# A change to a kernel

A Trainium2 kernel in raw Bass. Each change is traced through the code before it is run; then its result is given, and at the end why.

## The inputs

From the reference program:

~~~python
D_MODEL = 1024
BATCH = 1
SEQ = 256
DEPTH = 1
CHUNK = 64
Q_BLOCK = 128
SB_HEAD_DIM = 64
SB_HEADS = D_MODEL // 128
SB_WIDTH = SB_HEADS * SB_HEAD_DIM
SSM_WIDTH = D_MODEL // 2
SSM_GROUP = 16
SSM_GROUPS = SSM_WIDTH // SSM_GROUP
SSM_STATE = 64
N_MEM = 256
XA_HEADS = 4
XA_HEAD_DIM = D_MODEL // XA_HEADS
D_FF = 11 * D_MODEL // 4
CONV_WIDTH = 3
RMS_EPS = 1e-6
IN_WIDTH = 3 * SB_WIDTH + SSM_WIDTH + 2 * D_MODEL
DEPTH_2 = 2
GRID_W = 64
CTX_LEN = 256
N_MIXERS = 2
N_HEADS = 8
HEAD_DIM = D_MODEL // N_HEADS
N_GROUPS = 4
EXPERTS_PER_GROUP = 8
N_EXPERTS = N_GROUPS * EXPERTS_PER_GROUP
TOP_K = 2
D_EXPERT = D_MODEL // 2
MOE_BLOCK = 128
N_MOD = 6
EPS = 1e-6
_drawn_inputs = setup_inputs
def setup_inputs(seed=0):
    out = dict(first_inputs(seed))
    for name, value in second_inputs(seed + 1).items():
        if name != "x":
            out[name + "_2"] = value
    return out
def setup_inputs(seed=0):
    import zlib
    import numpy as np
    out = dict(_drawn_inputs(seed))
    spreads = {}
    factors = {'b_gate': 8.0,
     'ssm_a_re': 8.0,
     'ssm_b_re': 3.762,
     'ssm_b_im': 3.493,
     'ssm_c_re': 3.444,
     'ssm_c_im': 3.526,
     'ssm_b_glu': 8.0,
     'ffn_conv_b': 6.322,
     'ctx_2': 3.96,
     'c_ctx_2': 5.771,
     'ada_b_2': 2.747,
     'norm_mix_2': 3.159,
     'norm_ffn_2': 3.941,
     'onorm_a_2': 8.0}
    for name, (base, spread) in spreads.items():
        noise = np.random.default_rng([zlib.crc32(name.encode()), seed]).standard_normal(out[name].shape)
        drawn = base * np.exp(spread * noise) if base else spread * noise
        out[name] = jnp.asarray(drawn.astype(out[name].dtype))
    for name, factor in factors.items():
        out[name] = (out[name] * factor).astype(out[name].dtype)
    return out
~~~

## The kernel

This version passes the check below. Parts that the changes do not touch are left out, as marked.

~~~python
from contextlib import ExitStack
import concourse.bass as bass
from concourse import mybir
from concourse.alu_op_type import AluOpType as ALU
F32 = mybir.dt.float32
U32 = mybir.dt.uint32
I32 = mybir.dt.int32
ACT = mybir.ActivationFunctionType
AX = mybir.AxisListType
P = 128
T = 256
TT = T // P
D = 1024
KC = D // P
# ... lines 15 to 27 left out
FC = D_FF // P
NH = 8
N_EXP, N_GRP, E_GRP = 32, 4, 8
# ... lines 31 to 41 left out
    def __init__(self, sem, step=1):
        self.sem, self.step, self.count, self.base = sem, step, 0, 0
    def tick(self):
        self.count += self.step
        return self.step
    def at(self, k):
        return self.base + self.step * k
class Kit:
    def __init__(self, nc, ctx, io):
        self.nc, self.ctx, self.io = nc, ctx, io
# ... lines 52 to 56 left out
        self.slot, self.before, self.first_expert_tile = [], [], {}
# ... lines 58 to 65 left out
    def sb(self, name, shape, dt=F32, ctx=None):
        return (ctx or self.ctx).enter_context(self.nc.sbuf_tensor(self.unique(name), shape, dt))
    def ps(self, name, shape, ctx, dt=F32):
        return ctx.enter_context(self.nc.psum_tensor(self.unique(name), shape, dt))
    def counter(self, name, step=1):
        name = SHARED.get(name, name)
        if name not in self.counters:
            self.counters[name] = Counter(self.ctx.enter_context(self.nc.semaphore(name)), step)
        return self.counters[name]
# ... lines 75 to 94 left out
    def issue(self, sp, done, until=None):
        while self.issued < (len(self.tiles) if until is None else until):
            g = self.issued
            slot, before = self.slot[g], self.before[g]
            if before >= done or self.ring[slot] is None:
                break
            if before >= 0:
                sp.wait_ge(self.products.sem, self.done_at[before])
            for off, shape, src in self.tiles[g]:
                dst = self.ring[slot][:, off:off + shape[0] * shape[1]]
                if len(src.shape) == 3:
                    dst = dst.rearrange("p (a n) -> p a n", a=shape[0])
                sp.dma_start(dst, src).then_inc(self.landed[slot], 16)
            self.issued += 1
# ... lines 109 to 113 left out
    def col(self, name, i=0):
        return self.params[:, self.cols[name] + i:self.cols[name] + i + 1]
def rows_of(w, c0, n):
    return w.rearrange("(k p) n -> p k n", p=P)[:, :, c0:c0 + n]
def queue_columns(K, w, n_total, n=512):
    for c in range(0, n_total, n):
        K.queue((0, (w.shape[0] // P, n), rows_of(w, c, n)))
def vector_rows(K):
# ... lines 122 to 124 left out
    for n in ("norm_mix_pre", "norm_mix_post", "norm_xa_pre", "norm_xa_post", "norm_mem",
# ... lines 126 to 143 left out
def stage_setup(K):
    nc, io = K.nc, K.io
    rows = vector_rows(K)
    n_rows = sum(a.shape[0] for _, a in rows)
    n_tiles = -(-n_rows // P)
    K.cols, pieces, at = {}, [], 0
    for name, a in rows:
        K.cols[name] = at
        done = 0
        while done < a.shape[0]:
            n = min(a.shape[0] - done, P - at % P)
            pieces.append((at // P, at % P, n, a[done:done + n]))
            done, at = done + n, at + n
    K.params = K.sb("params", [P, n_tiles * P])
    K.ident = K.sb("ident", [P, P])
    K.ones = K.sb("ones", [P, P])
    K.incl = K.sb("incl", [P, 2, P])
    K.after = K.sb("after", [P, P])
    K.xT = K.sb("xT", [P, KC, T])
    K.hT = K.sb("hT", [P, KC, T])
    K.rstd = K.sb("rstd", [P, T])
    K.epsb = K.sb("epsb", [P, 1])
    K.mods = [K.sb(f"mods{l}", [P, 2, 6 * KC]) for l in range(2)]
# ... lines 167 to 176 stand in the diff
        def _(sp):
            sp.dma_start(x_rows[:, :, :], io["x"][0].rearrange("(a p) d -> p a d", p=P)).then_inc(x_loads.sem, x_loads.tick())
            for t, r, n, a in pieces[:n_sync]:
# ... lines 180 to 191 stand in the diff
            pool.memset(K.ident[:, :], 0.0).then_inc(made.sem, made.tick())
            pool.memset(K.ones[:, :], 1.0).then_inc(made.sem, made.tick())
            pool.memset(K.epsb[:, :], EPS).then_inc(made.sem, made.tick())
            pool.wait_ge(made.sem, made.at(4))
            pool.affine_select(out=K.ident[:, :], in_=K.ident[:, :], compare_op=ALU.not_equal, fill=1.0,
                                       base=0, pattern=[[-1, P]], channel_multiplier=1).then_inc(made.sem, made.tick())
            pool.affine_select(out=K.incl[:, 0, :], in_=K.ones[:, :], compare_op=ALU.is_ge, fill=0.0,
                                       base=0, pattern=[[1, P]], channel_multiplier=-1).then_inc(made.sem, made.tick())
            pool.affine_select(out=K.incl[:, 1, :], in_=K.ones[:, :], compare_op=ALU.is_ge, fill=0.0,
                                       base=0, pattern=[[-1, P]], channel_multiplier=1).then_inc(made.sem, made.tick())
            pool.affine_select(out=K.after[:, :], in_=K.ones[:, :], compare_op=ALU.is_gt, fill=0.0,
                                       base=0, pattern=[[-1, P]], channel_multiplier=1).then_inc(made.sem, made.tick())
        quads = TT * KC // 4
        @block.tensor
        def _(pe):
            pe.wait_ge(made.sem, made.at(5))
            pe.wait_ge(x_loads.sem, x_loads.at(1))
            for q in range(quads + -(-n_tiles // 4)):
                if q >= 2:
                    pe.wait_ge(moved.sem, moved.at(q - 1))
                if q == quads:
                    pe.wait_ge(loads.sem, loads.at(len(pieces)))
                n = 4 if q < quads else min(4, n_tiles - 4 * (q - quads))
                for j in range(n):
                    if q < quads:
                        a, c = divmod(4 * q + j, KC)
                        src = x_rows[:, a, c * P:(c + 1) * P]
                    else:
# ... lines 220 to 228 stand in the diff
                    a, c = divmod(4 * q, KC)
                    dst = K.xT[:, c:c + 4, a * P:(a + 1) * P]
# ... lines 231 to 236 stand in the diff
    def load(self, eng, dram):
        landed = self.K.counter("rows_landed", 16)
        eng.dma_start(self.rows, dram.rearrange("(a p) d -> p a d", p=P)).then_inc(landed.sem, landed.tick())
    def begin(self, st):
        K = self.K
        self.landed, self.turned, self.moved = K.counter("rows_landed", 16), K.counter("rows_turned"), K.counter("rows_moved")
        self.squared, self.summed, self.rooted, self.normed = (K.counter(n) for n in (
            "norm_squared", "norm_summed", "norm_rooted", "norm_scaled"))
        self.ps = K.ps("rows_ps", [P, 2, 512], st)
    def turn(self, pe):
        pe.wait_ge(self.landed.sem, self.landed.count)
        for q in range(TT * KC // 4):
            if q >= 2:
                pe.wait_ge(self.moved.sem, self.moved.at(q - 1))
            for j in range(4):
                a, c = divmod(4 * q + j, KC)
                mm = pe.transpose(self.ps[:, q % 2, j * P:(j + 1) * P], self.rows[:, a, c * P:(c + 1) * P], self.K.ident[:, :])
            mm.then_inc(self.turned.sem, self.turned.tick())
    def sum(self, pe):
        for c in range(KC):
            if c % 4 == 0:
                pe.wait_ge(self.squared.sem, self.squared.at(c // 4 + 1))
            mm = pe.matmul(self.ps[:, 0, 0:T], self.K.ones[:, :], self.dst[:, c, :], start=c == 0, stop=c == KC - 1)
        mm.then_inc(self.summed.sem, self.summed.tick())
    def square(self, act):
        act.wait_ge(self.moved.sem, self.moved.at(4))
        for i in range(2):
            act.activation(self.dst[:, 4 * i:4 * i + 4, :], self.raw[:, 4 * i:4 * i + 4, :], ACT.Square,
                           scale=D ** -0.5).then_inc(self.squared.sem, self.squared.tick())
    def root(self, act):
        act.wait_ge(self.summed.sem, self.summed.at(1))
        act.activation(self.K.rstd[:, :], self.ps[:, 0, 0:T], ACT.Sqrt, bias=self.K.epsb[:, :]).then_inc(self.rooted.sem, self.rooted.tick())
    def shift_rows(self, act):
        for c in range(KC):
            act.wait_ge(self.normed.sem, self.normed.at(c + 1))
            act.activation(self.dst[:, c, :], self.dst[:, c, :], ACT.Identity, bias=self.shift(c))
    def on_dve(self, dve):
        K = self.K
        own = K.own["dve"]
        for q in range(TT * KC // 4):
            dve.wait_ge(self.turned.sem, self.turned.at(q + 1))
            a, c = divmod(4 * q, KC)
            dve.tensor_copy(self.raw[:, c:c + 4, a * P:(a + 1) * P],
                            self.ps[:, q % 2, :].rearrange("p (a n) -> p a n", n=P)).then_inc(self.moved.sem, self.moved.tick())
        dve.wait_ge(self.moved.sem, self.moved.at(4))
        dve.wait_ge(self.rooted.sem, self.rooted.at(1))
        dve.reciprocal(K.rstd[:, :], K.rstd[:, :]).then_inc(own.sem, own.tick())
        dve.wait_ge(own.sem, own.count)
        for c in range(KC):
            dve.scalar_tensor_tensor(out=self.dst[:, c, :], in0=self.raw[:, c, :], scalar=self.gain(c), in1=K.rstd[:, :],
                                     op0=ALU.mult, op1=ALU.mult).then_inc(self.normed.sem, self.normed.tick())
def stage_norm(K, src, dst, gain, shift=None, residual=None, post=None):
    nc = K.nc
    squared, summed, rooted, normed = (K.counter(n) for n in ("norm_squared", "norm_summed", "norm_rooted", "norm_scaled"))
    own = K.own["dve"]
    halves = 2
    with K.stage() as st:
        sq = dst if residual is None and src is not dst else K.sb("norm_sq", [P, KC, T], ctx=st)
        tmp = dst if residual is None else sq
        ss = K.ps("norm_ss", [P, 512], st)
        block = st.enter_context(nc.Block())
        n = KC // halves
        @block.scalar
        def _(act):
            for i in range(halves):
                act.activation(sq[:, i * n:(i + 1) * n, :], src[:, i * n:(i + 1) * n, :], ACT.Square,
                                          scale=D ** -0.5).then_inc(squared.sem, squared.tick())
            act.wait_ge(summed.sem, summed.at(1))
            act.activation(K.rstd[:, :], ss[:, 0:T], ACT.Sqrt, bias=K.epsb[:, :]).then_inc(rooted.sem, rooted.tick())
            if shift is not None:
                for c in range(KC):
                    act.wait_ge(normed.sem, normed.at(c + 1))
                    act.activation(dst[:, c, :], tmp[:, c, :], ACT.Identity, bias=shift(c))
        @block.tensor
        def _(pe):
            for c in range(KC):
                if c % n == 0:
                    pe.wait_ge(squared.sem, squared.at(c // n + 1))
                mm = pe.matmul(ss[:, 0:T], K.ones[:, :], sq[:, c, :], start=c == 0, stop=c == KC - 1)
            mm.then_inc(summed.sem, summed.tick())
        @block.vector
        def _(dve):
            dve.wait_ge(rooted.sem, rooted.at(1))
            dve.reciprocal(K.rstd[:, :], K.rstd[:, :]).then_inc(own.sem, own.tick())
            dve.wait_ge(own.sem, own.count)
            for c in range(KC):
                dve.scalar_tensor_tensor(out=tmp[:, c, :], in0=src[:, c, :], scalar=gain(c), in1=K.rstd[:, :],
                                                   op0=ALU.mult, op1=ALU.mult).then_inc(normed.sem, normed.tick())
        if residual is not None:
            @block.gpsimd
            def _(pool):
                for c in range(KC):
                    pool.wait_ge(normed.sem, normed.at(c + 1))
                    pool.tensor_tensor(dst[:, c, :], tmp[:, c, :], residual[:, c, :], ALU.add)
def stage_renorm(K, y, post, dst, pre, shift=None, fill=None):
    nc = K.nc
    squared, summed, rooted, scaled, normed, added, added_last = (K.counter(n) for n in (
# ... lines 334 to 339 left out
    with K.stage() as st:
        ss = K.ps("norm_ss", [P, 2, 512], st)
        ps = K.ps("linear_ps", [P, 4, 512], st) if fill else None
# ... lines 343 to 345 left out
        def _(act):
# ... lines 347 to 349 left out
            for i in range(2):
                act.activation(dst[:, 4 * i:4 * i + 4, :], y[:, 4 * i:4 * i + 4, :], ACT.Square,
                               scale=D ** -0.5).then_inc(squared.sem, squared.tick())
            act.wait_ge(summed.sem, summed.at(1))
            act.activation(K.rstd[:, :], ss[:, 0, 0:T], ACT.Sqrt, bias=K.epsb[:, :]).then_inc(rooted.sem, rooted.tick())
            for i in range(4):
# ... lines 356 to 360 left out
                act.activation(pair(dst, i), pair(K.xT, i), ACT.Square, scale=D ** -0.5).then_inc(squared.sem, squared.tick())
# ... lines 362 to 364 left out
            act.activation(K.rstd[:, :], ss[:, 1, 0:T], ACT.Sqrt, bias=K.epsb[:, :]).then_inc(rooted.sem, rooted.tick())
# ... lines 366 to 371 left out
        def _(pe):
# ... lines 373 to 380 left out
            for c in range(KC):
                if c % 4 == 0:
                    pe.wait_ge(squared.sem, squared.at(c // 4 + 1))
# ... lines 384 to 387 left out
            for c in range(KC):
                if c % 2 == 0:
                    pe.wait_ge(squared.sem, squared.at(2 + c // 2 + 1))
# ... lines 391 to 395 left out
        def _(dve):
            dve.wait_ge(rooted.sem, rooted.at(1))
            dve.reciprocal(K.rstd[:, :], K.rstd[:, :]).then_inc(own.sem, own.tick())
            dve.wait_ge(own.sem, own.count)
            for c in range(KC):
                dve.scalar_tensor_tensor(out=y[:, c, :], in0=y[:, c, :], scalar=post(c), in1=K.rstd[:, :],
                                         op0=ALU.mult, op1=ALU.mult).then_inc(scaled.sem, scaled.tick())
            dve.wait_ge(scaled.sem, scaled.at(KC))
            for c in range(by_pool, KC):
                dve.tensor_tensor(K.xT[:, c, :], y[:, c, :], K.xT[:, c, :], ALU.add).then_inc(added_last.sem, added_last.tick())
            dve.wait_ge(rooted.sem, rooted.at(2))
            dve.reciprocal(K.rstd[:, :], K.rstd[:, :]).then_inc(own.sem, own.tick())
# ... lines 408 to 412 left out
        def _(pool):
            for c in range(by_pool):
                pool.wait_ge(scaled.sem, scaled.at(c + 1))
                pool.tensor_tensor(K.xT[:, c, :], y[:, c, :], K.xT[:, c, :], ALU.add).then_inc(added.sem, added.tick())
# ... lines 417 to 419 left out
    K.used = g0 + tiles
def linear_stage(K, src, n_chunks, evac, kc=KC, per_tile=4, n=T, beside=None, token_major=()):
# ... lines 422 to 427 left out
        ps = K.ps("linear_ps", [P, banks, 512], st)
# ... lines 429 to 468 left out
    K.used = g0 + tiles
def stage_stick_breaking(K, qT, kT, v, oT):
# ... lines 471 to 474 left out
    scores, scaled, size, soft, masked, sums, arg, weights, causal, mixed, stored = (K.counter(x) for x in names)
    with K.stage() as st:
# ... lines 477 to 490 left out
        def _(pe):
            def make_scores(i):
                if i >= 1:
                    pe.wait_ge(scaled.sem, scaled.at(i))
# ... lines 495 to 531 left out
        def _(act):
            own = K.own["act"]
            def softplus_part(i):
# ... lines 535 to 538 left out
                act.activation(zs[:, b], z_ps[:, :, 0:W], ACT.Copy, scale=SB_DIM ** -0.5).then_inc(scaled.sem, scaled.tick())
                act.wait_ge(scaled.sem, scaled.at(i + 1))
                act.activation(ab[:, b], zs[:, b], ACT.Abs).then_inc(own.sem, own.tick())
                act.wait_ge(own.sem, own.count)
                act.activation(ab[:, b], ab[:, b], ACT.Exp, scale=-1.0).then_inc(own.sem, own.tick())
                act.wait_ge(own.sem, own.count)
                act.activation(ab[:, b], ab[:, b], ACT.Ln, bias=1.0).then_inc(size.sem, size.tick())
# ... lines 546 to 628 left out
def ssm_params(K, S, st):
    io = K.io
    loads = K.counter("ssm_loads", 16)
    made, turned, moved, angle, waved = (K.counter(x) for x in ("ssm_made", "rows_turned", "rows_moved", "ssm_angle", "ssm_waved"))
# ... lines 633 to 642 left out
    ps = K.ps("ssm_ps", [P, 3, 512], st)
# ... lines 644 to 646 left out
    def first_turns(pe):
        pe.wait_ge(made.sem, made.at(1))
        pe.transpose(ps[:, 0, 0:ST], ldr[:, :], K.ident[0:ST, 0:ST]).then_inc(turned.sem, turned.tick())
# ... lines 650 to 654 left out
    def turn_b(pe):
        pe.wait_ge(made.sem, made.at(3))
        pe.wait_ge(moved.sem, moved.at(3))
# ... lines 658 to 663 left out
    def angles(act):
        act.wait_ge(made.sem, made.at(2))
        act.activation(v(CO), v(PC), ACT.Sin, scale=turn).then_inc(angle.sem, angle.tick())
        act.activation(v(SI), v(PH), ACT.Sin, scale=turn).then_inc(angle.sem, angle.tick())
    def sines(act):
        act.wait_ge(made.sem, made.at(4))
        act.activation(S["sin"][:, :, :], rot[:, :, :], ACT.Sin, scale=turn).then_inc(waved.sem, waved.tick())
    def cosines(act):
        act.wait_ge(made.sem, made.at(5))
        act.activation(S["cos"][:, :, :], rot[:, :, :], ACT.Sin, scale=turn).then_inc(waved.sem, waved.tick())
    def programs(block):
# ... lines 675 to 709 left out
        def _(dve):
# ... lines 711 to 715 left out
            dve.tensor_copy(v(T0), ps[:, 0, 0:ST]).then_inc(moved.sem, moved.tick())
            dve.wait_ge(moved.sem, moved.at(1))
            exact_exp(K, dve, v(DT), v(T0), v(T1), v(T2), ints[:, :])
            dve.wait_ge(turned.sem, turned.at(2))
            for j in range(2):
                dve.tensor_copy(S["cT"][:, j], ps[:, 1 + j, :].rearrange("p (b c) -> p b c", b=4)).then_inc(moved.sem, moved.tick())
# ... lines 722 to 753 left out
            dve.reciprocal(v(DEN), v(DEN)).then_inc(own.sem, own.tick())
# ... lines 755 to 791 left out
            for j in range(2):
                dve.tensor_copy(S["bT"][:, j], ps[:, 1 + j, :].rearrange("p (b c) -> p b c", b=4)).then_inc(moved.sem, moved.tick())
# ... lines 794 to 813 left out
def stage_ssm_scan(K, S, uT, yT):
# ... lines 815 to 817 left out
    with K.stage() as st:
# ... lines 819 to 905 left out
        def _(act):
            for i in range(ST):
                if i >= 2:
                    act.wait_ge(scanned.sem, scanned.at(i - 1))
                act.activation(rr[:, i % 2, :], S["cos"][:, i, :], ACT.Identity, scale=0.0, bias=S["r"][:, i:i + 1]).then_inc(spread.sem, spread.tick())
# ... lines 911 to 931 left out
    linear_stage(K, yT, 4, evac, kc=4, beside=lambda st: ({}, {}, programs))
# ... lines 933 to 938 left out
        ps = K.ps("merge_ps", [P, 4, 512], st)
# ... lines 940 to 968 left out
    K.used = g0 + 2
def stage_cross(K, qT, kT, v, oT):
# ... lines 971 to 974 left out
    scores, peak, probs, normed, turned, moved, mixed, stored = (K.counter(x) for x in (
        "xa_scores", "xa_peak", "xa_probs", "xa_normed", "rows_turned", "rows_moved", "xa_mixed", "xa_stored"))
    with K.stage() as st:
# ... lines 978 to 986 left out
        def _(pe):
# ... lines 988 to 996 left out
            for i in range(steps):
# ... lines 998 to 1001 left out
                if i >= 2:
                    pe.wait_ge(moved.sem, moved.at(i - 1))
# ... lines 1004 to 1006 left out
                if a == TT - 1:
                    pe.wait_ge(moved.sem, moved.at(i + 1))
# ... lines 1009 to 1017 left out
        def _(dve):
            own = K.own["dve"]
            for i in range(steps):
# ... lines 1021 to 1026 left out
                dve.reciprocal(sm[:, i:i + 1], sm[:, i:i + 1]).then_inc(own.sem, own.tick())
# ... lines 1028 to 1034 left out
        def _(act):
            for i in range(steps):
# ... lines 1037 to 1040 left out
                act.activation(p[:, i % 2, :], s_ps[:, i % 2, 0:T], ACT.Exp, bias=nm[:, i:i + 1],
                                        scale=dim ** -0.5, accum_out=sm[:, i:i + 1]).then_inc(probs.sem, probs.tick())
# ... lines 1043 to 1045 left out
                act.activation(pT[:, h % 2, :, a * P:(a + 1) * P],
                                        t_ps[:, i % 2, 0:T].rearrange("p (m q) -> p m q", m=TT), ACT.Copy).then_inc(moved.sem, moved.tick())
def stage_ffn_up(K, src, hid, context):
    nc = K.nc
    full, base, conved, gelued, made = K.products, K.counter("conv_base"), K.counter("conv_done"), K.counter("ffn_gelued"), K.counter("ffn_made")
    g0, per = K.used, 2
    with K.stage() as st:
        cv = K.sb("ffn_cv", [P, 2, 2, T], ctx=st)
        ps = K.ps("ffn_ps", [P, 4, 512], st)
# ... lines 1055 to 1070 left out
        def _(act):
            context.load(act, K.io["ctx_2"][0])
            for c in range(FC):
# ... lines 1074 to 1076 left out
                for j in range(2):
                    act.activation(cv[:, c % 2, j, :], ps[:, c % 4, j * T:(j + 1) * T], ACT.Identity,
                                           scale=K.col("ffn_conv_w2", j * FC + c), bias=K.col("ffn_conv_b", j * FC + c)).then_inc(base.sem, base.tick())
# ... lines 1080 to 1082 left out
        def _(dve):
            own = K.own["dve"]
            for c in range(FC):
                dve.wait_ge(base.sem, base.at(2 * c + 2))
                for lag in (1, 2):
                    for j in range(2):
                        out = cv[:, c % 2, j, lag:T]
                        ins = dve.scalar_tensor_tensor(out=out, in0=ps[:, c % 4, j * T:(j + 1) * T - lag],
                                                       scalar=K.col(f"ffn_conv_w{2 - lag}", j * FC + c), in1=out,
# ... lines 1092 to 1103 left out
        def _(sp):
            K.issue(sp, g0 + FC // per)
    K.used = g0 + FC // per
def stage_ffn_down(K, hid, dst, extra, context):
# ... lines 1108 to 1111 left out
    with K.stage() as st:
        ps = K.ps("down_ps", [P, KC // 2, 2, T], st)
# ... lines 1114 to 1130 left out
        def _(act):
            context.square(act)
            context.root(act)
            context.shift_rows(act)
            act.wait_ge(full.sem, full.at(FC))
            for c in range(0, KC, 2):
                act.activation(dst[:, c:c + 2, :], ps[:, c // 2, :, :], ACT.Copy).then_inc(taken.sem, taken.tick())
# ... lines 1138 to 1142 left out
        def _(sp):
            K.issue(sp, g0 + tiles)
    K.used = g0 + tiles
def copy_to(dst):
    return lambda act, t, j, ps: act.activation(dst[:, 4 * t + j, :], ps, ACT.Copy)
def queue_first_block(K):
    io = K.io
    queue_columns(K, io["w_in"][0], 4096)
    ada = [(l, c) for l in range(2) for c in range(0, 6 * D, 512)]
# ... lines 1152 to 1156 left out
    for n in ("w_branch_attn", "w_branch_ssm"):
        K.queue((0, (4, D), rows_of(io[n][0], 0, D)))
    queue_columns(K, io["w_out"][0], D)
    for n in ("xa_wk", "xa_wv", "xa_wq", "xa_wo"):
        queue_columns(K, io[n][0], D)
    for c in range(0, FC, 2):
        K.queue((0, (KC, 2 * P), rows_of(io["ffn_w_up"][0], c * P, 2 * P)),
                (2 * P * KC, (KC, 2 * P), rows_of(io["ffn_w_up"][0], D_FF + c * P, 2 * P)))
    for f in range(0, FC, 4):
        n = min(4, FC - f)
        K.queue((0, (n, D), io["ffn_w_down"][0][f * P:(f + n) * P].rearrange("(k p) n -> p k n", p=P)))
def first_block(K):
    gain = lambda name: (lambda c: K.col(name, c))
    with ExitStack() as K.part:
        proj = K.sb("proj", [P, 32, T], ctx=K.part)
        yT = K.sb("ssm_y", [P, 4, T], ctx=K.part)
        v = proj[:, 8:12, :].rearrange("p (a b) t -> p a (b t)", a=TT)
        ada_setup(K)
        with ExitStack() as banks:
            with ExitStack() as ssm:
# ... lines 1177 to 1183 stand in the diff
                    c = 4 * t + j
                    if c < 16:
                        return act.activation(proj[:, c, :], ps, ACT.Copy)
                    return act.activation(proj[:, c, :], ps, ACT.Sigmoid, bias=K.col("b_gate", c - 16))
                linear_stage(K, K.hT, 32, evac, token_major=(2,), beside=lambda st: ssm_params(K, S, st))
                K.ada["ps"], K.ada["t_ps"] = K.ps("ada_ps", [P, 512], banks), K.ps("ada_t", [P, 512], banks)
                stage_ssm_scan(K, S, proj[:, 12:16, :], yT)
            o_ssm = K.sb("o_ssm", [P, 4, T], ctx=K.part)
            o_attn = K.sb("o_attn", [P, 4, T], ctx=K.part)
            stage_glu(K, yT, o_ssm)
            stage_stick_breaking(K, proj[:, 0:4, :], proj[:, 4:8, :], v, o_attn)
            memT, turned_mem, kT, qT = (K.sb(n, [P, KC, T], ctx=K.part) for n in ("memT", "mem_turned", "xa_kT", "xa_qT"))
            values = K.sb("xa_v", [P, TT, D], ctx=K.part)
            mem = Rows(K, values[:, :, :], turned_mem, memT, gain("norm_mem"))
            stage_merge(K, o_attn, o_ssm, proj[:, 16:32, :], K.hT, mem)
            linear_stage(K, K.hT, KC, copy_to(proj), beside=lambda st: mem_beside(K, mem, st))
        stage_renorm(K, proj[:, 0:KC, :], gain("norm_mix_post"), K.hT, gain("norm_xa_pre"), fill=(memT, copy_to(kT)))
        linear_stage(K, memT, KC, lambda act, t, j, ps: act.activation(values[:, j, t * 512:(t + 1) * 512], ps, ACT.Copy),
                     token_major=(0, 1))
        linear_stage(K, K.hT, KC, copy_to(qT))
        stage_cross(K, qT, kT, values, K.hT)
        linear_stage(K, K.hT, KC, copy_to(qT))
        stage_renorm(K, qT, gain("norm_xa_post"), K.hT, gain("norm_ffn_pre"))
def mem_beside(K, mem, st):
# ... lines 1208 to 1214 left out
    return {0: mem.turn, 1: mem.sum}, {(0, 2): mem.square, (1, 2): mem.root}, programs
def first_block_ffn(K, extra, context, dst, pre, shift):
    gain = lambda name: (lambda c: K.col(name, c))
    with ExitStack() as K.part:
        hid = K.sb("ffn_hid", [P, FC, T], ctx=K.part)
        stage_ffn_up(K, K.hT, hid, context)
        stage_ffn_down(K, hid, K.hT, extra, context)
        stage_renorm(K, K.hT, gain("norm_ffn_post"), dst, pre, shift=shift)
def ada_setup(K):
    K.ada = {"row": K.sb("ada_row", [P, 512], ctx=K.part), "c": K.sb("ada_c", [P, KC, 62], ctx=K.part),
             "parts": K.sb("ada_parts", [P, 32], ctx=K.part)}
def ada_beside(K, first, n):
    full, free = K.products, K.counter("ada_free")
    row, c, parts, ps, t_ps = (K.ada[x] for x in ("row", "c", "parts", "ps", "t_ps"))
    tiles = t_ps[:, 0:2 * 4 * 2 * ADA].rearrange("p (i j r) -> p i j r", j=4, r=2)
    g0 = K.used
    K.used = g0 + n
# ... lines 1232 to 1248 left out
def ada_conditions(K, dve, act):
    silued, cleared = K.counter("ada_silued"), K.counter("ada_cleared")
    c, parts = K.ada["c"], K.ada["parts"]
    if dve:
        dve.memset(c[:, :, :], 0.0).then_inc(cleared.sem, cleared.tick())
        dve.tensor_reduce(parts[:, :], K.ident[:, :].rearrange("p (j r) -> p r j", j=4), AX.X,
# ... lines 1255 to 1277 left out
def stage_head_norm(K, S, t, n, scale, eps_scale=1.0, gain=None, times=None, refill=False, eps=None):
    nc = K.nc
    squared, summed, rooted, spread, scaled, done = (K.counter(x) for x in (
        "norm_squared", "norm_summed", "norm_rooted", "hn_spread", "norm_scaled", "hn_done"))
    inverted = K.counter("hn_inverted")
    with K.stage() as st:
        sq = K.sb("hn_sq", [P, 2, n], ctx=st)
        r = K.sb("hn_r", [NH, n], ctx=st)
        ps = K.ps("hn_ps", [P, 3, 512], st)
        block = st.enter_context(nc.Block())
        @block.scalar
        def _(act):
            for h in range(NH):
                if h >= 2:
                    act.wait_ge(summed.sem, summed.at(h - 1))
                act.activation(sq[:, h % 2, :], t[:, h, 0:n], ACT.Square, scale=eps_scale ** 0.5).then_inc(squared.sem, squared.tick())
            act.wait_ge(summed.sem, summed.at(NH if eps is None else NH + 1))
            act.activation(r[:, :], ps[0:NH, 0, 0:n], ACT.Sqrt,
                           bias=K.epsb[0:NH, :] if eps is None else 0.0).then_inc(rooted.sem, rooted.tick())
        @block.tensor
        def _(pe):
            for h in range(NH):
                pe.wait_ge(squared.sem, squared.at(h + 1))
# ... lines 1301 to 1308 left out
            pe.wait_ge(inverted.sem, inverted.at(1))
            for h in range(NH):
                if h >= 2:
                    pe.wait_ge(scaled.sem, scaled.at(h - 1))
                pe.matmul(ps[:, 1 + h % 2, 0:n], K.ident[0:NH, h:h + 1].broadcast_to([NH, P]), r[:, :], start=True, stop=True).then_inc(spread.sem, spread.tick())
        @block.vector
        def _(dve):
            dve.wait_ge(rooted.sem, rooted.at(1))
            dve.reciprocal(r[:, :], r[:, :]).then_inc(inverted.sem, inverted.tick())
            for h in range(NH):
                dve.wait_ge(spread.sem, spread.at(h + 1))
                dve.scalar_tensor_tensor(out=t[:, h, 0:n], in0=t[:, h, 0:n],
                                                   scalar=scale if gain is None else gain, in1=ps[:, 1 + h % 2, 0:n],
                                                   op0=ALU.mult, op1=ALU.mult).then_inc(scaled.sem, scaled.tick())
# ... lines 1323 to 1326 left out
        if times is not None:
            @block.gpsimd
            def _(pool):
                for h in range(NH):
                    pool.wait_ge(scaled.sem, scaled.at(h + 1))
                    pool.tensor_tensor(t[:, h, 0:n], t[:, h, 0:n], times[:, h, 0:n], ALU.mult).then_inc(done.sem, done.tick())
def delta_setup(K, S):
    loads, made = K.counter("delta_loads", 16), K.counter("delta_made")
# ... lines 1335 to 1357 left out
BLK = 32
# ... lines 1359 to 1388 left out
def solving(K, S, LT, XT, Y, B, tmp, side):
# ... lines 1390 to 1392 left out
    quads = [slice(BLK * b, BLK * b + BLK) for b in range(4)]
    flat = Y.rearrange("p i j -> p (i j)")
    def on_act(act, what, g, fresh):
        if what == "sort":
# ... lines 1397 to 1401 left out
            for r in quads:
                act.activation(mixed_tiles[r], LT[g][r, :, r], ACT.Copy).then_inc(dl["sorted"].sem, dl["sorted"].tick())
        elif what == "sorted":
            act.wait_ge(dl["turned_in"].sem, dl["turned_in"].at(g + 1))
            act.activation(mixed_tiles, B[:, :, :].rearrange("p i j -> p j i"), ACT.Copy,
                           scale=side[:, 1:2]).then_inc(dl["mixed"].sem, dl["mixed"].tick())
        elif what == "mix":
            last = 2 * (BLK - 1) if fresh == 0 else 2 * (BLK - 1 - fresh)
            act.wait_ge(dl["solved"].sem, dl["solved"].at(last if fresh else last * (g + 1)))
            act.activation(mixed_tiles, Y.rearrange("p i j -> p j i"), ACT.Copy,
                           scale=side[:, 1:2]).then_inc(dl["mixed"].sem, dl["mixed"].tick())
        elif what == "spread":
# ... lines 1414 to 1416 left out
            for r in quads:
                act.activation(XT[g][r, :, r], mixed_tiles[r], ACT.Copy).then_inc(dl["spread"].sem, dl["spread"].tick())
# ... lines 1419 to 1453 left out
def stage_delta_front(K, S, src, kT, v, qT, z):
# ... lines 1455 to 1466 left out
    with K.stage() as st:
# ... lines 1468 to 1475 left out
        ps = K.ps("dl_front", [P, 6, 512], st)
# ... lines 1477 to 1484 left out
        col = lambda t, d, tile, h: t[:, d, tile, h:h + 1]
        at = lambda d, h: 16 * d + 4 * (h % HG)
# ... lines 1487 to 1497 left out
        def _(pe):
            for what, h, k in front_schedule():
# ... lines 1500 to 1522 left out
                elif what == "size":
                    pe.wait_ge(dl["squared"].sem, dl["squared"].at(h + 1))
# ... lines 1525 to 1529 left out
                elif what == "front":
                    pe.wait_ge(dl["scaled"].sem, dl["scaled"].at(h // HG + 1))
# ... lines 1532 to 1558 left out
        def _(pool):
            pool.memset(XT[0][:, :, :], 0.0)
            for what, h, k in front_schedule():
                if what == "size":
# ... lines 1563 to 1566 left out
                    pool.tensor_tensor(sq[:, h % 2, 0:segs * T], dst[:, c, 0:segs * T], dst[:, c, 0:segs * T],
                                       ALU.mult).then_inc(dl["squared"].sem, dl["squared"].tick())
# ... lines 1569 to 1584 left out
        def _(act):
            for what, h, k in front_schedule():
                if what == "gates":
# ... lines 1588 to 1593 left out
                    act.activation(b[:, :], b[:, :], ACT.Exp, scale=-1.0).then_inc(dg["took"].sem, dg["took"].tick())
                    act.activation(S["rows"][:, 1, :], S["rows"][:, 1, :], ACT.Exp).then_inc(dg["size"].sem, dg["size"].tick())
                    act.wait_ge(dg["took"].sem, dg["took"].at(4))
                    act.activation(b[:, :], b[:, :], ACT.Ln, bias=1.0).then_inc(dg["size"].sem, dg["size"].tick())
# ... lines 1598 to 1602 left out
                elif what == "chunk":
# ... lines 1604 to 1611 left out
                    act.activation(cv[:, h % 2, 0:segs, :], seg, ACT.Copy, scale=K.col("conv_a1", taps + c)).then_inc(base.sem, base.tick())
                    act.wait_ge(conved.sem, conved.at(h + 1))
                    act.activation(to, cv[:, h % 2, 0:segs, :], ACT.Silu).then_inc(out.sem, out.tick())
                elif what == "sizes":
                    first, last = (0, 32) if h == 0 else (32, 48)
                    act.wait_ge(dl["sized"].sem, dl["sized"].at(KC + HG * (h + 1)))
                    act.activation(lnx[:, first:last], size_ps[:, first:last], ACT.Ln, bias=K.epsb[:, :]).then_inc(dl["logs"].sem, dl["logs"].tick())
                    act.wait_ge(dl["logs"].sem, dl["logs"].at(3 * h + 1))
                    if h:
                        act.wait_ge(dl["scaled"].sem, dl["scaled"].at(1))
                    act.activation(rk[:, :, :].rearrange("p t i -> p (t i)"), lnx[:, last - 16:last], ACT.Exp,
                                   scale=-0.5).then_inc(dl["logs"].sem, dl["logs"].tick())
# ... lines 1624 to 1636 left out
                elif what == "turn":
                    act.wait_ge(dl["turned"].sem, dl["turned"].at(h + 1))
                    act.activation(v[:, h, :], ps[:, 5, :], ACT.Copy).then_inc(dl["turned_moved"].sem, dl["turned_moved"].tick())
# ... lines 1640 to 1642 left out
        def _(dve):
# ... lines 1644 to 1648 left out
            for what, h, k in front_schedule():
# ... lines 1650 to 1684 left out
                elif what == "sizes":
# ... lines 1686 to 1698 left out
                    dve.scalar_tensor_tensor(out=S["nrk"][:, :, :, group], in0=S["negegc"][:, :, :, group], scalar=-1.0,
                                             in1=both(rk[:, :, :]), op0=ALU.mult, op1=ALU.mult).then_inc(dl["scaled"].sem, dl["scaled"].tick())
# ... lines 1701 to 1720 left out
    K.used = g0 + 8
# ... lines 1722 to 1754 left out
def stage_delta(K, S, qT, kT, v):
# ... lines 1756 to 1761 left out
    with K.stage() as st:
# ... lines 1763 to 1769 left out
        ps = K.ps("dl_ps", [P, 6, 512], st)
# ... lines 1771 to 1782 left out
        col = lambda t, d, tile, h: t[:, d, tile, h:h + 1]
        at = lambda d, h: 16 * d + 4 * (h % HG)
# ... lines 1785 to 1883 left out
        def _(act):
            act.wait_ge(K.own["pool"].sem, K.own["pool"].count)
            for what, h, k in delta_schedule():
                g = h // HG
                if what == "flip":
                    act.wait_ge(dl["flipped"].sem, dl["flipped"].at(2 * h + 1))
                    act.activation(XN[:, 0], flip_ps(0), ACT.Copy).then_inc(dl["fn0"].sem, dl["fn0"].tick())
# ... lines 1891 to 1900 left out
                elif what == "join" and k == 0:
# ... lines 1902 to 1905 left out
                    act.activation(XN[quad(2), 1, :, quad(3)], near_ps(1)[quad(2), :, :], ACT.Copy,
                                   scale=-1.0).then_inc(dl["low1"].sem, dl["low1"].tick())
                elif what == "keys":
                    act.wait_ge(dl["turned"].sem, dl["turned"].at(h + 1))
                    act.activation(kn[:, h % 2], keys_ps, ACT.Copy).then_inc(dl["keys"].sem, dl["keys"].tick())
# ... lines 1911 to 1919 left out
                elif what == "state" and k == 3:
                    act.wait_ge(dl["state"].sem, dl["state"].at(2 * (4 * h + 3) + 2))
                    act.activation(qT[:, h, :].rearrange("p (t n) -> p t n", t=TT), o_ps, ACT.Copy).then_inc(dl["o_taken"].sem, dl["o_taken"].tick())
# ... lines 1923 to 1961 left out
def grid_conv_beside(K, proj, cv):
    made, conved, free = K.counter("gc_made"), K.counter("conv_done"), K.counter("linear_free")
    def programs(block):
# ... lines 1965 to 1970 left out
        def _(dve):
            own = K.own["dve"]
            for c in range(KC):
                dve.wait_ge(made.sem, made.at(c + 1))
                u, o = proj[:, 2 * KC + c, :], cv[:, c, :]
                dve.tensor_scalar(o, u, K.col("conv_b1", c), None, ALU.mult).then_inc(own.sem, own.tick())
# ... lines 1977 to 1990 left out
def stage_moe_head(K, l, y, gate, gains, shift, R):
    nc = K.nc
    added, squared, scaled, weighed, full, sized, rooted, inverted, biased, moved_bias, rowed, shifted = (K.counter(x) for x in (
        "ada_added", "norm_squared", "norm_scaled", "rt_weighed", "rt_full", "norm_summed", "norm_rooted", "hn_inverted",
        "rt_biased", "rt_bias_moved", "rt_rowed", "rt_shifted"))
    tops, size, exps, chosen, counted, made = (K.counter(x) for x in (
        "rt_tops", "rt_size", "rt_exps", "rt_chosen", "rt_counted", "rt_made"))
    turned, moved = K.counter("rows_turned"), K.counter("rows_moved")
    NG = N_GRP + N_EXP
    with K.stage() as st:
        rw = K.routers[:, l]
        gain = lambda k: gains[:, k:k + 1]
# ... lines 2003 to 2006 left out
        root = K.sb("rt_root", [P, TT], ctx=st)
        bias = K.sb("rt_bias", [P, NG], ctx=st)
# ... lines 2009 to 2019 left out
        b_ps, n_ps, c_ps = small[:, 0:NG], small[:, 64:64 + TT], small[:, 128:128 + 3 * N_EXP]
# ... lines 2021 to 2023 left out
        quads = [divmod(4 * q, KC) for q in range(TT * KC // 4)]
# ... lines 2025 to 2031 left out
        def _(pool):
# ... lines 2033 to 2038 left out
            for q in (0, 1):
                pool.wait_ge(squared.sem, squared.at(2 * q + 2))
# ... lines 2041 to 2082 left out
        def _(act):
            for i in range(KC // 2):
                act.wait_ge(added.sem, added.at(2 * i + 2))
                act.activation(wide(i), K.xT[:, 2 * i:2 * i + 2, :], ACT.Square,
                               scale=D ** -0.5).then_inc(squared.sem, squared.tick())
# ... lines 2088 to 2212 left out
    step(dve.tensor_reduce(R["at"][:, :, :], where[:, :, 0:2, :], AX.X, ALU.add))
# ... lines 2214 to 2243 left out
    R["at"] = K.sb("route_at", [P, TT, 2], ctx=part)
# ... lines 2245 to 2424 left out
                    dve.tensor_scalar(pick[:, t, cols], iota[:, cols], R["at"][:, t, 0:1], None, ALU.is_equal).then_inc(own.sem, own.tick())
                dve.wait_ge(own.sem, own.count)
                for t in range(TT):
                    ins = dve.scalar_tensor_tensor(out=pick[:, t, cols], in0=iota[:, cols], scalar=R["at"][:, t, 1:2],
                                                   in1=pick[:, t, cols], op0=ALU.is_equal, op1=ALU.add)
# ... lines 2430 to 2470 left out
    K.used = g0 + 6 * pairs
def stage_experts_left(K, l, R, gate):
# ... lines 2473 to 2475 left out
    hT = K.hT
    loads, diag, spread, weights, gate_up, silued, gated, hidden, y_done, turned, moved = (
# ... lines 2478 to 2567 left out
def stage_output(K, out):
    nc = K.nc
    squared, summed, rooted, inverted, scaled = (K.counter(n) for n in (
# ... lines 2571 to 2573 left out
    with K.stage() as st:
        rows = K.sb("out_rows", [P, TT, D], ctx=st)
        sq = K.sb("out_sq", [P, KC, T], ctx=st)
        root = K.sb("out_root", [P, TT + 1], ctx=st)
        ps = K.ps("out_ps", [P, 4, 512], st)
        n_ps = K.ps("out_sizes", [P, 512], st)
# ... lines 2580 to 2582 left out
        def _(act):
            act.activation(root[:, TT:TT + 1], K.epsb[:, :], ACT.Sqrt)
            for i in range(KC // 2):
                act.activation(sq[:, 2 * i:2 * i + 2, :], K.xT[:, 2 * i:2 * i + 2, :], ACT.Square,
                               scale=D ** -0.5).then_inc(squared.sem, squared.tick())
# ... lines 2588 to 2590 left out
            for t in range(TT):
                act.wait_ge(turned.sem, turned.at(TT + t + 1))
                act.activation(rows[:, t, 512:1024], ps[:, 2 + t, :], ACT.Copy,
                               scale=root[:, t:t + 1]).then_inc(right_done.sem, right_done.tick())
# ... lines 2595 to 2639 left out
def second_block(K):
    mod = lambda l, v, i: (lambda c: K.mods[l][:, v, i * KC + c:i * KC + c + 1])
    gain = lambda l, v, i: (lambda c: K.gains[l][:, v, i, c:c + 1])
    K.routers = K.sb("routers", [P, 2, KC, N_GRP + N_EXP])
# ... lines 2644 to 2647 left out
        S = {n: K.sb("dn_" + n, [P, 2, 4, NH], ctx=part) for n in ("beta", "gc", "gl", "egl", "negegc", "ekd")}
# ... lines 2649 to 2670 left out
        stage_head_norm(K, S, qT, T, 1.0, eps_scale=1.0 / P, gain=K.col("onorm"), times=K.hT, refill=True, eps=S["eps"])
# ... lines 2672 to 2696 left out
        K = Kit(nc, ctx, io)
# ... lines 2698 to 2726 left out
~~~

## The check

Each version is built for the chip and then run in the instruction-level simulator with its race detector on. The run must end, and the outputs must be finite and agree with the reference within bounds. A version can fail by a data race, a semaphore race, a deadlock, NaN or inf, wrong values, a read of memory that it has not written, or a refusal by the build. The simulator fills memory that was never written with NaN and refuses most reads of bytes that still belong to an earlier tile.

## Change 1, to the kernel above

~~~diff
--- before.py
+++ after.py
@@ -167,10 +167,16 @@
     K.gains = [K.sb(f"gains{l}", [P, 2, 2, KC]) for l in range(2)]
     loads, x_loads, made = K.counter("setup_loads", 16), K.counter("setup_x", 16), K.counter("setup_made")
     turned, moved = K.counter("rows_turned"), K.counter("rows_moved")
+    squared, rooted, inverted, scaled, chunked = (K.counter(n) for n in (
+        "norm_squared", "norm_rooted", "hn_inverted", "norm_scaled", "rt_rowed"))
     with K.stage() as st:
         table = K.sb("param_rows", [P, n_tiles, P], ctx=st)
         x_rows = K.sb("x_rows", [P, TT, D], ctx=st)
+        n_rows = K.sb("x_normed", [P, TT, D], ctx=st)
+        root = K.sb("x_root", [P, TT + 1], ctx=st)
         ps = K.ps("setup_ps", [P, 2, 512], st)
+        n_ps = K.ps("setup_normed", [P, KC // 2, 2, T], st)
+        gain = lambda c: K.col("norm_mix_pre", c)
         block = st.enter_context(nc.Block())
         n_sync = len(pieces) // 2
         @block.sync
@@ -180,12 +186,27 @@
                 if t == n_tiles - 1:
                     sp.wait_ge(made.sem, made.at(1))
                 sp.dma_start(table[r:r + n, t, :], a).then_inc(loads.sem, loads.tick())
-            K.issue(sp, 0)
+            K.issue(sp, 0, until=2)
+        all_moved = TT * KC // 4 + -(-n_tiles // 4)
         @block.scalar
         def _(act):
             act.wait_ge(made.sem, made.at(1))
             for t, r, n, a in pieces[n_sync:]:
                 act.dma_start(table[r:r + n, t, :], a).then_inc(loads.sem, loads.tick())
+            act.wait_ge(made.sem, made.at(4))
+            act.activation(root[:, TT:TT + 1], K.epsb[:, :], ACT.Sqrt)
+            act.wait_ge(x_loads.sem, x_loads.at(1))
+            for t in range(TT):
+                act.activation(n_rows[:, t, :], x_rows[:, t, :], ACT.Square, scale=D ** -0.5,
+                               accum_out=root[:, t:t + 1]).then_inc(squared.sem, squared.tick())
+            act.wait_ge(squared.sem, squared.at(TT))
+            act.activation(root[:, 0:TT], root[:, 0:TT], ACT.Sqrt, bias=K.epsb[:, :]).then_inc(rooted.sem, rooted.tick())
+            act.wait_ge(inverted.sem, inverted.at(1))
+            act.activation(n_rows[:, 1, :], x_rows[:, 1, :], ACT.Copy, scale=root[:, 1:2]).then_inc(scaled.sem, scaled.tick())
+            act.wait_ge(moved.sem, moved.at(all_moved))
+            for c in (2, 3, 6, 7):
+                act.wait_ge(chunked.sem, chunked.at(c // 2 + 1))
+                act.activation(K.hT[:, c, :], n_ps[:, c // 2, c % 2, :], ACT.Copy, scale=gain(c))
         @block.gpsimd
         def _(pool):
             pool.memset(table[:, n_tiles - 1, :], 0.0).then_inc(made.sem, made.tick())
@@ -220,9 +241,20 @@
                         src = table[:, 4 * (q - quads) + j, :]
                     mm = pe.transpose(ps[:, q % 2, j * P:(j + 1) * P], src, K.ident[:, :])
                 mm.then_inc(turned.sem, turned.tick())
+            pe.wait_ge(scaled.sem, scaled.at(2))
+            for c in range(KC):
+                for t in range(TT):
+                    mm = pe.transpose(n_ps[:, c // 2, c % 2, t * P:(t + 1) * P], n_rows[:, t, c * P:(c + 1) * P], K.ident[:, :])
+                if c % 2:
+                    mm.then_inc(chunked.sem, chunked.tick())
         @block.vector
         def _(dve):
             for q in range(quads + -(-n_tiles // 4)):
+                if q == quads:
+                    dve.wait_ge(rooted.sem, rooted.at(1))
+                    dve.reciprocal(root[:, 0:TT], root[:, 0:TT]).then_inc(inverted.sem, inverted.tick())
+                    dve.wait_ge(inverted.sem, inverted.at(1))
+                    dve.tensor_scalar(n_rows[:, 0, :], x_rows[:, 0, :], root[:, 0:1], None, ALU.mult).then_inc(scaled.sem, scaled.tick())
                 dve.wait_ge(turned.sem, turned.at(q + 1))
                 n = 4 if q < quads else min(4, n_tiles - 4 * (q - quads))
                 if q < quads:
@@ -231,6 +263,10 @@
                 else:
                     dst = K.params[:, 4 * (q - quads) * P:(4 * (q - quads) + n) * P].rearrange("p (a n) -> p a n", n=P)
                 dve.tensor_copy(dst, ps[:, q % 2, 0:n * P].rearrange("p (a n) -> p a n", n=P)).then_inc(moved.sem, moved.tick())
+            dve.wait_ge(moved.sem, moved.at(all_moved))
+            for c in (0, 1, 4, 5):
+                dve.wait_ge(chunked.sem, chunked.at(c // 2 + 1))
+                dve.tensor_scalar(K.hT[:, c, :], n_ps[:, c // 2, c % 2, :], gain(c), None, ALU.mult)
 class Rows:
     def __init__(self, K, rows, raw, dst, gain, shift=None):
         self.K, self.rows, self.raw, self.dst, self.gain, self.shift = K, rows, raw, dst, gain, shift
@@ -1177,7 +1213,6 @@
                 S = {"sin": K.sb("ssm_sin", [P, ST, T], ctx=ssm), "cos": K.sb("ssm_cos", [P, ST, T], ctx=ssm),
                      "bT": K.sb("ssm_bT", [P, 2, 4, P], ctx=ssm), "cT": K.sb("ssm_cT", [P, 3, 4, P], ctx=ssm),
                      "r": K.sb("ssm_r", [P, ST], ctx=ssm)}
-                stage_norm(K, K.xT, K.hT, gain("norm_mix_pre"))
                 def evac(act, t, j, ps):
                     if t == 2:
                         return act.activation(v[:, j, :], ps, ACT.Copy)
~~~

### Trace

**Step 1. The diff in order.**
- Hunk 1, counters: `norm_squared`, `norm_rooted`, `hn_inverted`, `norm_scaled` and `rt_rowed` are fetched.
- Hunk 1, buffers: `n_rows` [128,2,1024] (8 KiB per partition), `root` [128,3], `n_ps` [128,4,2,256] (four PSUM banks), and a `gain` lambda.
- Hunk 2, sync: `K.issue(sp, 0)` becomes `until=2`.
- Hunk 2, scalar: a Sqrt into `root[:, 2:3]`, two Squares with `accum_out`, a Sqrt over `root[:, 0:2]`, a Copy of row tile 1, and `hT` chunks 2, 3, 6, 7.
- Hunk 3, tensor: 16 transposes into `n_ps`, four `chunked` increments. Vector: reciprocal, row tile 0, and `hT` chunks 0, 1, 4, 5.
- Hunk 4: `stage_norm(K, K.xT, K.hT, ...)` is removed from `first_block`.

**Step 2. Names.** `n_rows` was an integer. Its only printed use, `n_tiles = -(-n_rows // P)`, runs before the rebinding, and the later loops use `n_tiles` and `pieces`. `all_moved` is defined in the stage body before the engine functions that use it. The local `gain` goes through `K.cols["norm_mix_pre"]`, a name in `vector_rows`.

**Step 3. Space.** `setup_ps` takes two banks and `n_ps` takes 4 × 2 × 256 × 4 B = 8 KiB, so four; six of eight banks in all. SBUF grows by 8 KiB plus 12 bytes, in a stage that runs before `proj` (32 KiB) and its companions exist. The ring's size is in left-out lines, so the total cannot be formed.

**Step 4. Weight queue.** Could `until=2` lose a tile? `issue` starts from `self.issued` and breaks when `before >= done`. With `done` 0 it takes only tiles with `before` negative, so the cap merely leaves some for a later `K.issue` call. Other stages call it with `g0 + tiles`. The calls inside `linear_stage` are left out. An index failure would need fewer than two tiles queued before setup; the original call in this place served to prefetch queued tiles, but the queueing order is not printed.

**Step 5. First accesses on the scalar engine.** Pool's first four increments are the memsets of `table`, `ident`, `ones`, `epsb`; Pool itself waits for `made.at(4)` before any select, so a fifth increment cannot stand in. `act.wait_ge(made.sem, made.at(4))` therefore covers `epsb`. The Sqrt writes column 2 alone, which nobody reads. `x_loads.at(1)` is 16, the full count of the one x DMA, before the Squares.

**Step 6. Accumulators.** Square t writes junk squares to `n_rows[:, t, :]` and its sum to `root[:, t:t+1]`. Is `root` read unwritten? The Trainium skill states that the accumulator output sums the fp32 results along the free dimension; `stage_cross` uses the same operand form for its exponent sums. After t = 0 and 1, `squared` is 2 and `act.wait_ge(squared.sem, squared.at(TT))` precedes the in-place Sqrt. The scale D^-0.5 is squared into 1/1024, so `root` holds sqrt(mean + eps).

**Step 7. Vector at q = 4.** `quads` = 2·8/4 = 4. Trips q = 0..3 copy x as before. At q = 4, `dve.wait_ge(rooted.sem, rooted.at(1))` orders the reciprocal after the Sqrt; `inverted.at(1)` then orders the `tensor_scalar` after the reciprocal. Row tile 0 overwrites its squares: both Squares finished before `rooted`, so the overwrite is ordered. Scalar waits on `inverted` before reading `root[:, 1:2]`, and its overwrite of row tile 1 follows its own `squared` wait.

**Step 8. Can the engines lock?** PE at q = 2 waits for one move, at q = 3 for two, at q = 4 for three and all parameter loads. Vector makes four moves before it needs `rooted`, which needs only x, the memsets and scalar's own work. Scalar's share of the parameter DMAs is issued before that work. Vector returns to `turned.at(5)`; PE needs nothing from the normalisation until its loop ends. Then `scaled.at(2)` needs one increment from vector and one from scalar, both already behind waits that can be met. Scalar waits for `all_moved` only after giving its increment. No cycle.

**Step 9. Two engines on one semaphore.** `scaled` receives exactly two increments, and its only wait here asks for two. Whichever arrives first, neither alone can satisfy it, so the wait means both row tiles. `SHARED` could alias names and is left out; `stage_moe_head` uses the five new names with `rows_turned` and `rows_moved`. Its contents for `setup_made` cannot be judged.

**Step 10. Transposes and PSUM.** For c = 0, t = 0 and 1 write columns 0–255 of bank 0; c = 1 fills 256–511 and increments `chunked` to 1. c = 3 finishes bank 1, c = 7 bank 3. The skill says matmuls complete in program order, so the increment on the last transpose covers all four. Four transposes in a bank accumulate nothing, so their flags cannot harm one another. Vector reads banks 0 and 2, scalar banks 1 and 3, each after `chunked.at(c // 2 + 1)`. While PE writes bank 1, vector can only be in bank 0 or `setup_ps`. No bank is shared at once.

**Step 11. Gains and operands.** Both evacuators wait for `moved.at(all_moved)`, the last parameter copy, before reading `gain(c)`. Only vector increments `moved`. Each evacuation has one PSUM input and an SBUF pointer scalar; `ACT.Copy` with a pointer scale already stands in `stage_output`, and `tensor_scalar` with `None` in `grid_conv_beside`.

**Step 12. Values.** Row t of x is scaled by its own 1/rms on its own partition, transposed, then multiplied by the per-feature gain. Chunk c, columns t·128 onwards, matches the `xT` layout. This equals the removed norm up to rounding.

**Step 13. Waits lost with `stage_norm`.** It wrote `hT` and `rstd`. Later norms rewrite `rstd` before reading it: each printed Sqrt precedes its reciprocal. The `hT` writes carry no increment, so their readers rely on the block's end, as the final `ACT.Identity` writes in `stage_norm` did with `shift`. `ada_setup` and the `ssm` allocations in between write no `hT`.

**Step 14. Weighing.** No printed line yields a fault. The riskiest access is the overwrite of `n_rows` by two engines followed by the transposes; `pe.wait_ge(scaled.sem, scaled.at(2))`, behind the `rooted` and `inverted` waits, closes it. What remains uncertain is the left-out `SHARED` map, queue code and SBUF total. The forecast is that it should pass.

Verdict before the run: it passes the check (chance of passing: 85 in 100).

### Result

The version passed the check. It also gave the right result on a Trainium2 chip.

## Why change 1 passed

A near version failed with a data race:

~~~text
PsumBankConflict: PSUM bank conflict (core 0): Activation READ(setup_normed) and the earlier DVE READ(setup_normed) both use PSUM bank 2, partitions 0-31, and nothing orders them: the earlier instruction is DVE instruction #9 and engine Activation is only synchronized with DVE instructions through #8.
[cut]
~~~

From that version to this one:

~~~diff
--- before.py
+++ after.py
@@ -205,7 +205,7 @@
             act.activation(n_rows[:, 1, :], x_rows[:, 1, :], ACT.Copy, scale=root[:, 1:2]).then_inc(scaled.sem, scaled.tick())
             act.wait_ge(moved.sem, moved.at(all_moved))
-            for c in range(1, KC, 2):
+            for c in (2, 3, 6, 7):
                 act.wait_ge(chunked.sem, chunked.at(c // 2 + 1))
-                act.activation(K.hT[:, c, :], n_ps[:, c // 2, 1, :], ACT.Copy, scale=gain(c))
+                act.activation(K.hT[:, c, :], n_ps[:, c // 2, c % 2, :], ACT.Copy, scale=gain(c))
         @block.gpsimd
         def _(pool):
@@ -265,7 +265,7 @@
                 dve.tensor_copy(dst, ps[:, q % 2, 0:n * P].rearrange("p (a n) -> p a n", n=P)).then_inc(moved.sem, moved.tick())
             dve.wait_ge(moved.sem, moved.at(all_moved))
-            for c in range(0, KC, 2):
+            for c in (0, 1, 4, 5):
                 dve.wait_ge(chunked.sem, chunked.at(c // 2 + 1))
-                dve.tensor_scalar(K.hT[:, c, :], n_ps[:, c // 2, 0, :], gain(c), None, ALU.mult)
+                dve.tensor_scalar(K.hT[:, c, :], n_ps[:, c // 2, c % 2, :], gain(c), None, ALU.mult)
 class Rows:
     def __init__(self, K, rows, raw, dst, gain, shift=None):
~~~

The easiest place to break is the evacuation of `n_ps`, whose four banks each hold two chunks. Vector loops `for c in (0, 1, 4, 5):`, so `c // 2` is 0, 0, 2, 2. Scalar loops `for c in (2, 3, 6, 7):`, giving 1, 1, 3, 3. No bank of `setup_normed` is read by both engines. PE writes are kept away by `chunked.at(c // 2 + 1)`, whose increment sits on a bank's last transpose.

The near version used `range(0, KC, 2)` on vector and `range(1, KC, 2)` on scalar. Both engines then met banks 0, 1, 2 and 3 of the tensor, in different columns, with no wait between them. The message names two reads of `setup_normed` in PSUM bank 2, "and nothing orders them". Likely this is the tensor's first bank, after two for `setup_ps`: scalar is synchronized through DVE instruction #8, likely the copy behind `moved.at(all_moved)`, which makes #9 the read of chunk 0, against scalar's chunk 1.

The rule comes from the message and from the Trainium skill's PSUM page: two engines on one bank and quadrant collide, reads against reads included, even at disjoint columns. That page reports wrong data for colliding readers.

The trace in hindsight. The forecast was right. Step 10 decided it: it found vector on banks 0 and 2 and scalar on 1 and 3.

Step 1 is false in its numbering: "Hunk 4: `stage_norm(K, K.xT, K.hT, ...)` is removed". Five hunks are printed; the removal is the fifth, and vector's `hT` loop is the fourth.

Step 14 ranked the overwrite of `n_rows` as riskiest, while the near run broke at the bank split that step 10 had closed.

Steps 3, 4 and 9 left the SBUF total, the queue and `SHARED` open because their lines are left out. The pass settles these for this build and run.

To carry over. When a change splits the evacuation of a PSUM tensor between ScalarE and VectorE, work out the bank of every trip on each engine. If both read one bank and quadrant, a wait must order them, even for reads of different columns.
